# A change to a kernel

A Trainium2 kernel in Tile. Each change is traced through the code before it is run; then its result is given, and at the end why.

## The inputs

From the reference program:

~~~python
D_MODEL = 1024
BATCH = 1
SEQ = 256
DEPTH = 2
HEAD_DIM = 64
DIL_GROUPS = ((128, 1), (512, 4), (2048, 16))
DIL_HEADS_PER_GROUP = 4
DIL_HEADS = DIL_HEADS_PER_GROUP * len(DIL_GROUPS)
DIL_WIDTH = DIL_HEADS * HEAD_DIM
DIL_OUT = DIL_HEADS_PER_GROUP * HEAD_DIM
HYENA_WIDTH = 512
HYENA_ORDER = 2
HYENA_BANDS = 16
HYENA_EMB = 2 * HYENA_BANDS + 1
HYENA_HIDDEN = 64
HYENA_DECAY_MIN = -math.log(1e-2) / 1.5
HYENA_DECAY_MAX = -math.log(1e-2) / 0.3
SHORT_CONV = 3
HY_IN = (HYENA_ORDER + 1) * HYENA_WIDTH
SWA_Q_HEADS = 8
SWA_KV_HEADS = 2
SWA_RADIUS = 128
SWA_BLOCK = 128
SWA_WIDTH = SWA_Q_HEADS * HEAD_DIM
SWA_IN = (SWA_Q_HEADS + 2 * SWA_KV_HEADS) * HEAD_DIM
N_BRANCHES = 3
GATE_IN = N_BRANCHES * D_MODEL
IN_SPLITS = (3 * DIL_WIDTH, 3 * DIL_WIDTH + HY_IN, 3 * DIL_WIDTH + HY_IN + SWA_IN)
IN_WIDTH = 3 * DIL_WIDTH + HY_IN + SWA_IN + GATE_IN
ROPE_THETA = 10000.0
PEER_HEADS = 8
PEER_KEYS = 128
PEER_EXPERTS = PEER_KEYS * PEER_KEYS
PEER_QUERY = 256
~~~

The reference program's inputs, by name, type and shape:

~~~text
x: float32 [1, 256, 1024]
c: float32 [1, 1024]
w_ada: float32 [2, 1024, 6144]
b_ada: float32 [2, 6144]
w_in: float32 [2, 1024, 7680]
conv_w: float32 [2, 3, 1536]
conv_b: float32 [2, 1536]
hy_w1: float32 [2, 33, 64]
hy_b1: float32 [2, 64]
hy_w2: float32 [2, 64, 64]
hy_b2: float32 [2, 64]
hy_w3: float32 [2, 64, 2048]
hy_freq: float32 [2, 2, 64]
hy_log_decay: float32 [2, 2048]
hy_bias: float32 [2, 2, 512]
attn_sink: float32 [2, 8]
w_branch_a: float32 [2, 256, 1024]
w_branch_b: float32 [2, 512, 1024]
w_branch_c: float32 [2, 512, 1024]
w_out: float32 [2, 1024, 1024]
ln_g: float32 [2, 2, 1024]
ln_b: float32 [2, 2, 1024]
peer_wq: float32 [2, 1024, 2048]
peer_keys: float32 [2, 8, 2, 128, 128]
peer_u: float32 [2, 16384, 1024]
peer_v: float32 [2, 16384, 1024]
~~~

## The kernel

This version passes the check below. Parts that the changes do not touch are left out, as marked.

~~~python
import math
from contextlib import ExitStack
import ml_dtypes
import numpy as np
import concourse.bass as bass
from concourse import mybir
F32 = mybir.dt.float32
F32R = mybir.dt.float32r
BF16 = mybir.dt.bfloat16
F16 = mybir.dt.float16
U32 = mybir.dt.uint32
AF = mybir.ActivationFunctionType
# ... lines 13 to 16 left out
ALPHA = (2 * DEPTH) ** 0.25
LN_EPS = 1e-5
# ... lines 19 to 25 stand in the diff
PI_IN = 3.1415925
MAGIC = 12582912.0
# ... lines 28 to 31 left out
    return c1, c2, c3
class Stream:
# ... lines 34 to 86 stand in the diff
    def add(self, gen):
        self.queue.append(gen)
    def pump(self, n=1):
        for _ in range(n):
            while self.queue:
# ... lines 92 to 94 left out
                except StopIteration:
                    self.queue.pop(0)
            if not self.queue:
                return
    def half(self, i):
        if i == 2:
            self.pump()
    def each(self, i):
        self.pump()
    def drain(self):
        while self.queue:
            self.pump()
class Trunk:
    def __init__(self, tc, ctx, a, out):
# ... lines 109 to 111 left out
        self.keep = ctx.enter_context(tc.tile_pool(name="keep", bufs=1))
        self.rawp = ctx.enter_context(tc.tile_pool(name="rawp", bufs=3))
        self.hip = ctx.enter_context(tc.tile_pool(name="hip", bufs=3))
        self.wk = ctx.enter_context(tc.tile_pool(name="wk", bufs=6))
        self.sm = ctx.enter_context(tc.tile_pool(name="sm", bufs=2))
        self.pj = ctx.enter_context(tc.tile_pool(name="pj", bufs=2, space=PSUM))
        self.bgp = ctx.enter_context(tc.tile_pool(name="bgp", bufs=4, space=PSUM))
        self.st = Stream(nc, self.rawp, self.hip, 3, 2)
        self.bg = Background()
        self.stats = {}
        self.loader = nc.scalar
    def pair(self):
        t = self.pj.tile([128, 2, 512], F32, tag="pj", name="pj")
        return [t[:, 0, :], t[:, 1, :]]
    def bp(self, shape=(128, 512)):
        return self.bgp.tile(list(shape), F32, tag="bg", name="bg")
    def load(self, t, ap):
        self.loader.dma_start(out=t, in_=ap)
    def tok_mm(self, psums, xh, xl, hl, k0, nk, K, Ts=(0, 1), mid=None):
        wh, wl = hl
        wh = wh.rearrange("p (k n) -> p k n", k=nk)
        wl = wl.rearrange("p (k n) -> p k n", k=nk)
        for kk in range(nk):
            k = k0 + kk
            for T in Ts:
                if mid and (kk or T):
                    mid(2 * kk + T)
                s = slice(T * 128, T * 128 + 128)
                for j, (l, m) in enumerate(((xh, wh), (xl, wh), (xh, wl))):
                    self.nc.tensor.matmul(psums[T], l[:, k, s], m[:, kk, :],
                                          start=(k == 0 and j == 0), stop=(k == K - 1 and j == 2))
    def feat_mm(self, ps, xh, xl, hl, mid=None):
# ... lines 144 to 158 left out
        for _ in range(3):
# ... lines 160 to 162 left out
    def setup(self):
# ... lines 164 to 186 left out
        self.uh = self.keep.tile([128, 8, 256], F32R, name="uh")
        self.ul = self.keep.tile([128, 8, 256], F32R, name="ul")
# ... lines 189 to 193 left out
    def start(self):
        nc, a, st = self.nc, self.a, self.st
        with self.tc.tile_pool(name="su", bufs=5) as su:
            tiles = []
# ... lines 198 to 201 left out
            def sums(kp):
                acc = [self.wk.tile([128, 512], F32, tag="wk", name="acc0") for _ in range(2)]
# ... lines 204 to 231 left out
            acc = sums(0)
            def products(n, kp):
                self.tok_mm(pairs[n], self.uh, self.ul, st.get(("tok", 0, n, kp)), 2 * kp, 2, 8)
                self.bg.pump()
                next(loads, None)
            for kp in range(4):
# ... lines 238 to 240 left out
                if kp < 3:
                    acc = sums(kp + 1)
# ... lines 243 to 254 left out
    def plan(self):
        a, st = self.a, self.st
        n2 = (128 - N1 - NG) // 2
        for l in range(DEPTH):
            def tok(*ns):
                for n in ns:
                    for kp in range(4):
                        st.add(("tok", l, n, kp), a["wtok"][l, n, kp], "vg"[kp % 2])
            if l == 0:
                for kp in range(4):
                    for n in (5, 4):
                        st.add(("tok", l, n, kp), a["wtok"][l, n, kp], "g")
# ... lines 267 to 273 stand in the diff
            tok(6, 7, 10, 11, 8, 9)
            for b in (0, 2, 1):
                for h in range(2):
                    for i in self.br_tiles(b, h):
# ... lines 278 to 286 stand in the diff
                st.add(("u", l, i), a["u"][l, i], "g")
            vseq = self.vseq()
            for p in range(len(vseq)):
# ... lines 290 to 300 stand in the diff
            return [h]
        return [2 + (b - 1) * 4 + h * 2 + i for i in range(2)]
    def ada_load(self):
        while self.ada_next < min(self.ada_pos + 3, len(self.ada_todo)):
            i = self.ada_next
            l, j, k, h = self.ada_todo[i]
            t = self.sm.tile([128, 512], F32, tag="adaw", name="adaw", bufs=3)
# ... lines 308 to 310 left out
    def ada(self, until, most=1000):
        nc = self.nc
        while most:
# ... lines 314 to 324 left out
            if k == 0:
                self.acc = self.sm.tile([128, 512], F32, tag="acc", name="acc", bufs=1)
            acc = self.acc
# ... lines 328 to 357 left out
    def u_columns(self, sc, sh, ln):
        nc = self.nc
        if ln is not None:
            g, b = ln
            a2 = self.sm.tile([128, 8], F32, tag="a2", name="a2")
            b2 = self.sm.tile([128, 8], F32, tag="b2", name="b2")
            nc.gpsimd.tensor_tensor(out=a2, in0=g, in1=sc, op=ALU.mult)
            nc.gpsimd.tensor_tensor(out=b2, in0=b, in1=sc, op=ALU.mult)
            nc.gpsimd.tensor_tensor(out=b2, in0=b2, in1=sh, op=ALU.add)
            sc, sh = a2, b2
        self.ucol = sc, sh
    def u_part(self, T, k, pool=False):
        nc = self.nc
        sc, sh = self.ucol
        ts = slice(T * 128, T * 128 + 128)
        p = self.bp((128, 2, 128))
        t = self.wk.tile([128, 2, 128], F32, tag="wk", name="uft")
        hi, lo = self.uh[:, k:k + 2, ts], self.ul[:, k:k + 2, ts]
        for i in range(2):
# ... lines 377 to 389 stand in the diff
        if h == 0:
            self.stats[T] = self.sm.tile([128, 2, 6], F32, tag="stats", name="stats")
        sl = slice(h * 512, h * 512 + 512)
        t = self.wk.tile([128, 512], F32, tag="wk", name="nt")
        nc.vector.tensor_tensor(out=t, in0=acc, in1=self.gbc[:, sl], op=ALU.mult)
        nc.vector.scalar_tensor_tensor(out=self.x[:, T, sl], in0=self.x[:, T, sl], scalar=ALPHA, in1=t,
                                       op0=ALU.mult, op1=ALU.add)
        nc.vector.bn_stats(out=self.stats[T][:, h, :], in_=self.x[:, T, sl])
    def norm_stats(self, T):
# ... lines 399 to 404 left out
        nc.vector.tensor_scalar(out=v, in0=v, scalar1=LN_EPS, scalar2=None, op0=ALU.add)
        self.rsqrt(y, v, t)
# ... lines 407 to 414 stand in the diff
        return g[:, 0, :], g[:, 1, :]
    def scale_x(self, l, s):
        nc = self.nc
        for i, op in enumerate((ALU.mult, ALU.add)):
# ... lines 419 to 428 left out
    def filters(self, l):
        nc, a = self.nc, self.a
# ... lines 431 to 437 stand in the diff
            w2 = fp.tile([64, 64], F32, name="w2")
            self.load(w2, a["hy_w2"][l])
            col = fp.tile([64, 4], F32, name="col")
            self.load(col, a["hycol"][l])
            nt = fp.tile([128, 2], F32, name="nt")
            self.load(nt, a["negt"])
            w3 = fp.tile([64, 2048], F32, name="w3")
            ld = fp.tile([128, 2048], F32, name="ld")
            yield
            hcur, wcur = zt, w1
            for i in range(2):
# ... lines 449 to 456 stand in the diff
                nc.vector.tensor_scalar(out=rd, in0=rd, scalar1=MAGIC, scalar2=None, op0=ALU.subtract)
                for cc in (c1, c2, c3):
                    nc.vector.scalar_tensor_tensor(out=ar, in0=rd, scalar=-cc, in1=ar, op0=ALU.mult, op1=ALU.add)
                nc.vector.tensor_scalar(out=ar, in0=ar, scalar1=PI_IN, scalar2=-PI_IN, op0=ALU.min, op1=ALU.max)
                h = fp.tile([64, 256], F32, name=f"h{i}")
                nc.scalar.activation(out=h, in_=ar, func=AF.Sin)
# ... lines 463 to 466 left out
            yield
# ... lines 468 to 474 stand in the diff
                    d, o = divmod(n, 2)
# ... lines 476 to 478 left out
                    dec = hh[:, T, d, o, :]
                    nc.scalar.activation(out=dec, in_=ld[:, n * 512:n * 512 + 512], func=AF.Exp, scale=nt[:, T:T + 1])
# ... lines 481 to 485 left out
            nc.gpsimd.memset(hh[0:1, 0, 1, :, :], 0.0)
# ... lines 487 to 493 left out
            for o in range(2):
# ... lines 495 to 500 left out
                for T in range(2):
                    h0, h1 = hh[:, T, 0, o, :], hh[:, T, 1, o, :]
                    nc.gpsimd.tensor_tensor(out=su[:, T, o, :], in0=h0, in1=h1, op=ALU.add)
                    nc.gpsimd.tensor_tensor(out=h1, in0=h0, in1=h1, op=ALU.subtract)
# ... lines 505 to 510 left out
                nc.vector.tensor_reduce(out=sums[:, o, :], in_=p, op=ALU.add, axis=AX.X)
                yield
# ... lines 513 to 518 stand in the diff
                yield
            for o in range(2):
                for c in range(2):
                    src = hh[:, :, 1, o, :] if c else su[:, :, o, :]
                    self.spectrum(F[:, o, 2 * c:2 * c + 2, :], src, c)
                    yield
    def spectrum(self, out, z, c):
        nc = self.nc
        ps = [self.bp(), self.bp()]
        for P in range(2):
            nc.tensor.matmul(ps[P], self.fwd[:, P, c, :], z[:, P, :], start=True, stop=True)
        odd = self.wk.tile([128, 512], F32, tag="wk", name="odd")
# ... lines 531 to 541 left out
        t2 = self.wk.tile([128, w], F32, tag="wk", name="r2")
# ... lines 543 to 551 left out
    def rope_chunk(self, n, ps):
# ... lines 553 to 555 left out
        for T in range(2):
# ... lines 557 to 563 left out
        for T, r in enumerate(rs):
            ts = slice(T * 128, T * 128 + 128)
# ... lines 566 to 568 left out
            i0 = 0
            while i0 < w // 128:
# ... lines 571 to 584 left out
                i0 = i1
            yield
    def attention(self, l):
# ... lines 588 to 592 left out
        def scores(u):
# ... lines 594 to 624 left out
            else:
# ... lines 626 to 633 left out
                for i in range(4):
                    nc.scalar.activation(out=s[:, i, :], in_=s[:, i, :], func=AF.Exp, scale=0.125,
                                         bias=neg[:, i:i + 1], accum_out=den[:, i:i + 1])
# ... lines 637 to 685 left out
        def store():
            y, hi, lo, b, nb, qt = state.pop("out")
# ... lines 688 to 690 left out
            hi, lo = (t[:, b:b + nb, qt * 128:qt * 128 + 128] for t in (hi, lo))
# ... lines 692 to 711 left out
            t = self.wk.tile([128, 256], F32, tag="wk", name="hy")
# ... lines 713 to 720 left out
    def conv_out(self, n, t):
        nc = self.nc
        p = self.bp((128, 2, 128))
        for T in range(2):
            nc.tensor.transpose(p[:, T, :], t[:, T * 128:T * 128 + 128], self.ident)
        dst = self.z if n < 4 else self.p1
        nc.scalar.activation(out=dst[:, :, (n % 4) * 128:(n % 4) * 128 + 128], in_=p, func=AF.Copy)
    def hyena(self, l):
        nc = self.nc
        z, F, inv, Y, R, I = self.z, self.F, self.inv, self.Y, self.R, self.I
        t1, t2 = self.Yt[:, 0], self.Yt[:, 1]
        for o in range(2):
# ... lines 733 to 738 stand in the diff
            yield
            nc.vector.tensor_tensor(out=t1, in0=R, in1=fr, op=ALU.mult)
            nc.gpsimd.tensor_tensor(out=t2, in0=I, in1=fi, op=ALU.mult)
            nc.vector.tensor_tensor(out=R, in0=R, in1=fi, op=ALU.mult)
            nc.gpsimd.tensor_tensor(out=I, in0=I, in1=fr, op=ALU.mult)
            yield
            nc.vector.tensor_tensor(out=t1, in0=t1, in1=t2, op=ALU.subtract)
            yield
            nc.vector.tensor_tensor(out=Y[:, 0, :], in0=t1[:, 0, :], in1=t1[:, 1, :], op=ALU.add)
            nc.vector.tensor_tensor(out=R, in0=R, in1=I, op=ALU.add)
            nc.vector.tensor_tensor(out=Y[:, 1, :], in0=R[:, 0, :], in1=R[:, 1, :], op=ALU.subtract)
# ... lines 750 to 765 left out
            else:
                for c0 in range(0, 4, 2):
                    zt = self.wk.tile([128, 2, 256], F32, tag="wk", name="zt1")
# ... lines 769 to 773 left out
                    for c in range(2):
                        nc.scalar.activation(out=zt[:, c, :], in_=p[:, c, :], func=AF.Copy,
                                             scale=self.hb1[:, c0 + c:c0 + c + 1])
# ... lines 777 to 791 left out
        self.right = ExitStack()
# ... lines 793 to 806 left out
    def layer_loads(self, l):
# ... lines 808 to 820 left out
        if l == 0:
            it = self.wk.tile([128, 128], F32, tag="wk", name="iota32")
# ... lines 823 to 871 stand in the diff
            self.u_columns(self.adac[:, l, 1, :], self.adac[:, l, 0, :], self.lnc if l else None)
            pairs = {0: self.cross("tok", l, *self.end_experts())} if l else self.start()
            ca = ExitStack()
            ap = ca.enter_context(tc.tile_pool(name="attp", bufs=1))
# ... lines 876 to 881 left out
            scale = Background()
# ... lines 883 to 886 left out
            for n in (0, 5, 4, 1, 2, 3) if l else (5, 4, 0, 1, 2, 3):
                if n in pairs:
                    ps = pairs[n]
                else:
                    ps = self.pair()
                    for kp in range(4):
                        self.tok_mm(ps, self.uh, self.ul, self.st.get(("tok", l, n, kp)), 2 * kp, 2, 8,
                                    mid=self.bg.half)
                        self.ada((l, 4), 1)
                        self.bg.pump()
                        later.pump()
                later.drain()
                later.add(self.rope_chunk(n, ps))
# ... lines 900 to 906 stand in the diff
            self.p1 = yp.tile([128, 2, 512], F32, name="p1")
            self.p2T = yp.tile([128, 4, 256], F32, name="p2T")
            gates = {}
            def gate(b, h):
                ps = self.pair()
                for kp in range(4):
                    self.tok_mm(ps, self.uh, self.ul, self.st.get(("tok", l, 6 + 2 * b + h, kp)), 2 * kp, 2, 8,
                                mid=self.bg.half if b else self.bg.each)
                    if b == 0:
                        self.bg.pump()
                    else:
# ... lines 918 to 923 stand in the diff
            convs = []
            for n in range(12):
                p = self.pair()[0][:, 0:256]
                self.feat_mm(p, self.uh, self.ul, self.st.get(("hyd", l, n)),
                             mid=self.bg.half if n > 1 else later.half)
                if n == 1:
                    later.drain()
                    self.bg.add(self.attention(l))
                if n > 1 and convs[n - 2]:
                    self.conv_out(n - 2, convs[n - 2])
                convs.append(self.short_conv(n, p))
                if n % 2:
                    self.ada((l, 4), 1)
                self.bg.pump()
            for h in range(2):
                gate(0, h)
# ... lines 940 to 949 stand in the diff
            self.bg.add(self.hyena(l))
            ys = ((self.yah, self.yal, 2), (self.ybh, self.ybl, 4), (self.ych, self.ycl, 4))
            def branch(b):
                yh, yl, K = ys[b]
                for h in range(2):
                    ps = self.pair()
                    for i, t in enumerate(self.br_tiles(b, h)):
                        self.tok_mm(ps, yh, yl, self.st.get(("br", l, t)), 2 * i, 2, K)
                        self.ada((l, 4), 1)
                        self.bg.pump()
                        if b == 1 and h and i == 0:
                            self.merge(mg, (0, 2))
                    for T in range(2):
                        hs = slice(h * 512, h * 512 + 512)
                        g = gates[b, h][:, T, :]
                        if b == 0:
                            nc.vector.tensor_tensor(out=mg[:, T, hs], in0=ps[T], in1=g, op=ALU.mult)
                        else:
                            t = self.wk.tile([128, 512], F32, tag="wk", name="mt")
# ... lines 969 to 1008 stand in the diff
        for k in ks:
# ... lines 1010 to 1014 left out
            nc.scalar.activation(out=self.uh[:, k:k + 2, :], in_=p, func=AF.Copy)
            nc.vector.tensor_tensor(out=self.ul[:, k:k + 2, :], in0=p, in1=self.uh[:, k:k + 2, :].bitcast(F32),
                                    op=ALU.subtract)
    def u_block(self, l, i, p):
        self.feat_mm(p, self.uh, self.ul, self.st.get(("u", l, i)))
# ... lines 1020 to 1031 left out
    def select(self, sc, tp):
# ... lines 1033 to 1064 left out
        shape = [128, 2, 8, 16]
        m = tp.tile(shape, F32, name="late")
# ... lines 1067 to 1099 left out
        for _ in range(6):
            yield
        for T in range(2):
# ... lines 1103 to 1105 left out
            ts = slice(T * 128, T * 128 + 128)
# ... lines 1107 to 1113 left out
    def peer(self, l):
        nc, a, tc = self.nc, self.a, self.tc
        last = (l, 5) if l + 1 == DEPTH else (l + 1, 4)
        with ExitStack() as cx:
            pp = cx.enter_context(tc.tile_pool(name="pp", bufs=1))
            self.sel = pp.tile([128, 4, 256, 2], F16, name="sel")
            b1 = pp.tile([128, N1, 256], F32, name="b1")
            with tc.tile_pool(name="tp", bufs=1) as tp:
# ... lines 1122 to 1139 left out
                for T in range(2):
                    qn.append(self.wk.tile([128, 512], F32, tag="wk", name="qn"))
                    nc.scalar.activation(out=qn[T], in_=self.query[T], func=AF.Copy)
                def first_scores():
                    q = [self.wk.tile([128, 2, 256], F32, tag="wk", name="q") for _ in range(2)]
# ... lines 1145 to 1157 left out
                for hp in range(4, 16):
# ... lines 1159 to 1165 left out
                    q = self.wk.tile([128, 256], F32, tag="wk", name="q")
# ... lines 1167 to 1170 left out
                    if hp > 5:
                        self.bg.pump()
                score(*self.pend)
                for i in range(0, N1, 2):
                    p = self.bp((128, 2, 256))
                    for h in range(2):
                        self.u_block(l, i + h, p[:, h, :])
                        self.bg.pump(2)
# ... lines 1179 to 1187 stand in the diff
                io = self.iota.rearrange("p (i r) -> p i r", r=2).unsqueeze(1).to_broadcast(full)
                e1, e2, gh, gl = (self.sel[:, j, 8 * s:8 * s + 8, :].unsqueeze(2).to_broadcast(full) for j in range(4))
                B, A, L = (self.wk.tile([128, 8, 128], F16, tag="wk", name="hot") for _ in range(3))
# ... lines 1191 to 1193 left out
                nc.vector.tensor_tensor(out=Lv, in0=Av, in1=gl, op=ALU.mult)
                nc.vector.tensor_tensor(out=Av, in0=Av, in1=gh, op=ALU.mult)
# ... lines 1196 to 1202 stand in the diff
                if s + 1 < NG:
                    prepare(s + 1)
                A, B, L = onehot.pop(s)
                p = self.pj.tile([128, 8, 128], F32, tag="pj", name="gp")
                for i in range(8):
                    nc.tensor.matmul(p[:, i, :], B[:, i, :], A[:, i, :], start=True, stop=False)
# ... lines 1209 to 1220 stand in the diff
                self.u_block(l, N1 + s, p)
# ... lines 1222 to 1228 stand in the diff
            n2 = (128 - N1 - NG) // 2
            vseq = self.vseq()
# ... lines 1231 to 1243 stand in the diff
                    for h in range(2):
# ... lines 1245 to 1269 stand in the diff
                    scale.add(self.scale_x(l, 0))
                    if l + 1 < DEPTH:
                        self.lnc = self.ln_cols(l, 1)
                        self.open_layer(l + 1)
                        scale.add(self.layer_loads(l + 1))
            self.ada(last)
            scale.drain()
            self.loader = nc.scalar
            self.gate_row(l, 5)
    def v_mm(self, ph, pl, vh, vl, Ts, hs, start, stop):
        for T in Ts:
            s = slice(T * 128, T * 128 + 128)
            for h in hs:
                w = slice(h * 512, h * 512 + 512)
                for c, (x, v) in enumerate(((ph, vh), (pl, vh), (ph, vl))):
# ... lines 1285 to 1297 stand in the diff
        with self.tc.tile_pool(name="fin", bufs=1) as fp:
# ... lines 1299 to 1309 stand in the diff
            mr = fp.tile([128, 1], F32, name="mr")
            nc.vector.scalar_tensor_tensor(out=mr, in0=m, scalar=-1.0, in1=r, op0=ALU.mult, op1=ALU.mult)
            nc.scalar.activation(out=x, in_=x, func=AF.Identity, scale=r, bias=mr)
# ... lines 1313 to 1320 stand in the diff
                x = self.x[:, 1, s]
# ... lines 1322 to 1327 stand in the diff
        self.plan()
        for l in range(DEPTH):
            self.mixer(l)
            self.peer(l)
        self.finish()
def build(tc, a, out):
    with ExitStack() as ctx:
        t = Trunk(tc, ctx, a, out)
        with tc.manual_schedule():
            t.run()
def constants():
    f32 = np.float32
    S, HD = 256, 64
    pos = np.arange(S, dtype=f32)
    inv = np.power(f32(10000.0), -np.arange(0, HD, 2, dtype=f32) / f32(HD)).astype(f32)
    ang = pos[:, None] * inv[None, :]
    half = lambda t: np.ascontiguousarray(t.reshape(128, 2, -1)).astype(f32)
    tok = np.arange(S).reshape(128, 2).T.reshape(-1)
# ... lines 1346 to 1367 left out
def layout(i):
# ... lines 1369 to 1377 left out
    qa, ka, va, hy, qc, kc, vc, gt = np.split(w, np.cumsum([768, 768, 768, 1536, 512, 128, 128]), axis=2)
    qc = qc.reshape(L, D, 2, 4, 64).transpose(0, 1, 3, 2, 4).reshape(L, D, 512)
    tok = np.concatenate([qa, ka, qc, kc, vc, va, gt], axis=2)
# ... lines 1381 to 1419 left out
~~~

## The check

Each version is built for the chip and then run in the instruction-level simulator with its race detector on. The run must end, and the outputs must be finite and agree with the reference within bounds. A version can fail by a data race, a semaphore race, a deadlock, NaN or inf, wrong values, a read of memory that it has not written, or a refusal by the build. The simulator fills memory that was never written with NaN and refuses most reads of bytes that still belong to an earlier tile. Tile gives a tile its slot at its first write; tiles of one tag take their slots in the order in which the code first writes them, while other ready work may be reordered; a deadlock over slots is found when the kernel is built.

## Change 1, to the kernel above

~~~diff
--- before.py
+++ after.py
@@ -19,7 +19,9 @@
 NEG = -1e30
 LOWEST = -3.0e38
 N1 = 20
+NB = 48
 NG = 32
+TAIL = 5
 GATE_UNIT = 32768.0
 RSQRT_GUESS = float(0x5F3759DF)
 TWO_PI = 2.0 * math.pi
@@ -34,53 +36,59 @@
     def __init__(self, nc, raw_pool, part_pool, bufs, ahead):
         self.nc, self.raw_pool, self.part_pool = nc, raw_pool, part_pool
         self.bufs, self.ahead = bufs, ahead
-        self.items = []
-        self.pos = self.n_load = self.n_split = 0
+        self.items, self.ring = [], [0]
+        self.pos = self.n_load = self.n_split = self.free = 0
         self.raw, self.parts = {}, {}
-    def add(self, key, ap, split="v"):
-        self.items.append((key, ap, split))
+        self.hold, self.own = False, None
+    def add(self, key, ap, split="v", own=False):
+        self.items.append((key, ap, split, own))
+        self.ring.append(self.ring[-1] + (not own))
     def _load(self):
-        while self.n_load < len(self.items):
-            i = self.n_load
-            j = i - self.bufs
-            if j >= 0 and j >= (self.n_split if self.items[j][2] else self.pos):
-                return
+        while self.n_load < min(self.n_split + self.bufs, len(self.items)):
             t = self.raw_pool.tile([128, 1024], F32, tag="raw", name="raw")
-            ap = self.items[i][1]
-            self.nc.sync.dma_start(out=t[0:ap.shape[0], :], in_=ap)
-            self.raw[i] = t
+            self.nc.sync.dma_start(out=t, in_=self.items[self.n_load][1])
+            self.raw[self.n_load] = t
             self.n_load += 1
     def _split(self):
         i = self.n_split
         self._load()
         if i >= self.n_load:
             return False
-        if self.items[i][2]:
-            t = self.raw.pop(i)
-            h = self.part_pool.tile([128, 1024], F32R, tag="hi", name="hi")
-            w = self.part_pool.tile([128, 1024], F32R, tag="lo", name="lo")
-            self.nc.scalar.activation(out=h, in_=t, func=AF.Copy)
-            eng = self.nc.vector if self.items[i][2] == "v" else self.nc.gpsimd
-            eng.tensor_tensor(out=w, in0=t, in1=h.bitcast(F32), op=ALU.subtract)
-            self.parts[i] = h, w
+        _, _, eng, own = self.items[i]
+        if own:
+            if self.own is None:
+                return False
+            h, w = (self.own.tile([128, 1024], F32R, name=f"{n}{i}") for n in ("hi", "lo"))
+        else:
+            if self.ring[i] - self.bufs >= self.free:
+                return False
+            h, w = (self.part_pool.tile([128, 1024], F32R, tag=n, name=n) for n in ("hi", "lo"))
+        t = self.raw.pop(i)
+        self.nc.scalar.activation(out=h, in_=t, func=AF.Copy)
+        eng = self.nc.vector if eng == "v" else self.nc.gpsimd
+        eng.tensor_tensor(out=w, in0=t, in1=h.bitcast(F32), op=ALU.subtract)
+        self.parts[i] = h, w
         self.n_split += 1
+        self._load()
         return True
     def run(self, n=1):
         for _ in range(n):
-            if self.n_split < min(self.pos + self.bufs, len(self.items)):
+            if self.n_split < len(self.items):
                 self._split()
-    def get(self, key, ahead=None):
+    def release(self):
+        self.hold = False
+        self.free = self.ring[self.pos]
+    def get(self, key):
         i = self.pos
         assert self.items[i][0] == key, (self.items[i][0], key)
-        self.raw.pop(i - 1, None)
-        self.parts.pop(i - 1, None)
-        while self.n_split <= min(i + (self.ahead if ahead is None else ahead), len(self.items) - 1):
+        if not self.hold:
+            self.free = self.ring[i]
+        while self.n_split <= min(i + self.ahead, len(self.items) - 1):
             if not self._split():
                 assert self.n_split > i
                 break
-        self._load()
         self.pos += 1
-        return self.parts[i] if self.items[i][2] else self.raw[i]
+        return self.parts.pop(i)
 class Background:
     def __init__(self):
         self.queue = []
@@ -267,7 +275,7 @@
                 tok(0, 1, 2, 3)
             else:
                 for kp in range(4):
-                    st.add(("tok", l, 0, kp), a["wtok"][l, 0, kp], "gvgv"[kp])
+                    st.add(("tok", l, 0, kp), a["wtok"][l, 0, kp], "gvgv"[kp], True)
                 tok(5, 4, 1, 2, 3)
             for n in range(12):
                 st.add(("hyd", l, n), a["whyd"][l, n], "vg"[n % 2])
@@ -278,9 +286,9 @@
                         st.add(("br", l, i), a["wbr"][l, i], "vg"[i % 2])
             for h in range(2):
                 for kp in range(4):
-                    st.add(("out", l, h, kp), a["wout"][l, h, kp], "vg"[kp % 2])
+                    st.add(("out", l, h, kp), a["wout"][l, h, kp], "vg"[kp % 2], 4 * h + kp in (3, 4))
             for kp in range(4):
-                st.add(("wqt", l, 0, kp), a["wqt"][l, kp], "gvgv"[kp])
+                st.add(("wqt", l, 0, kp), a["wqt"][l, kp], "gvgv"[kp], True)
             for i in range(4, 16):
                 st.add(("wq", l, i), a["wq"][l, i], "g")
             for i in range(N1 + NG):
@@ -290,11 +298,12 @@
                 if p < n2:
                     for i in (2 * p, 2 * p + 1):
                         st.add(("u", l, N1 + NG + i), a["u"][l, N1 + NG + i])
-                for i in (2 * vseq[p], 2 * vseq[p] + 1):
-                    st.add(("v", l, i), a["v"][l, i])
+                for i in range(2):
+                    st.add(("v", l, 2 * vseq[p] + i), a["v"][l, 2 * vseq[p] + i],
+                           own=2 * (len(vseq) - p) - i in (TAIL, TAIL - 1))
     @staticmethod
     def vseq():
-        return [0] + list(range((N1 + NG) // 2, 64)) + list(range(N1 // 2, (N1 + NG) // 2)) + list(range(1, N1 // 2))
+        return [0] + list(range((N1 + NG) // 2, 64)) + list(range((N1 + NG) // 2 - 1, 0, -1))
     @staticmethod
     def br_tiles(b, h):
         if b == 0:
@@ -377,13 +386,12 @@
             nc.tensor.transpose(p[:, i, :], self.x[:, T, (k + i) * 128:(k + i) * 128 + 128], self.ident)
         for i in range(2):
             a, b = sc[:, k + i:k + i + 1], sh[:, k + i:k + i + 1]
-            nc.scalar.activation(out=t[:, i, :] if pool else hi[:, i, :], in_=p[:, i, :],
-                                 func=AF.Identity, scale=a, bias=b)
-            if not pool:
+            nc.scalar.activation(out=hi[:, i, :], in_=p[:, i, :], func=AF.Identity, scale=a, bias=b)
+            if pool:
+                nc.scalar.activation(out=t[:, i, :], in_=p[:, i, :], func=AF.Identity, scale=a, bias=b)
+            else:
                 nc.vector.tensor_scalar(out=t[:, i, :], in0=p[:, i, :], scalar1=a, scalar2=b,
                                         op0=ALU.mult, op1=ALU.add)
-        if pool:
-            nc.gpsimd.tensor_copy(hi, t)
         (nc.gpsimd if pool else nc.vector).tensor_tensor(out=lo, in0=t, in1=hi.bitcast(F32), op=ALU.subtract)
     def norm_part(self, T, h, acc):
         nc = self.nc
@@ -407,8 +415,9 @@
         return m[:, 0:1], y
     def norm_end(self, T):
         m, r = self.norm_stats(T)
-        self.nc.vector.tensor_scalar(out=self.x[:, T, :], in0=self.x[:, T, :], scalar1=m, scalar2=r,
-                                     op0=ALU.subtract, op1=ALU.mult)
+        for h in range(2):
+            x = self.x[:, T, h * 512:h * 512 + 512]
+            self.nc.vector.tensor_scalar(out=x, in0=x, scalar1=m, scalar2=r, op0=ALU.subtract, op1=ALU.mult)
     def ln_cols(self, l, s):
         g = self.sm.tile([128, 2, 8], F32, tag="lnc", name="lnc")
         self.load(g, self.a["lncol"][l, s])
@@ -431,7 +440,9 @@
         F = self.F
         c1, c2, c3 = two_pi_parts()
         with self.tc.tile_pool(name="fil", bufs=1, side="right") as fp:
-            zt = fp.tile([33, 256], F32, name="zt")
+            hh = fp.tile([128, 2, 2, 2, 512], F32, name="hh")
+            free = hh.rearrange("p a b c n -> p (a b c n)")
+            zt = free[0:33, 0:256]
             self.load(zt, a["zt"])
             w1 = fp.tile([33, 64], F32, name="w1")
             self.load(w1, a["hy_w1"][l])
@@ -449,8 +460,7 @@
                 p = self.bp((64, 256))
                 nc.tensor.matmul(p, wcur, hcur, start=True, stop=True)
                 yield
-                ar = fp.tile([64, 256], F32, tag="ar", name="ar")
-                rd = fp.tile([64, 256], F32, tag="rd", name="rd")
+                ar, rd = free[0:64, 256:512], free[0:64, 512:768]
                 nc.vector.tensor_scalar(out=ar, in0=p, scalar1=col[:, i:i + 1], scalar2=col[:, 2 + i:3 + i],
                                         op0=ALU.add, op1=ALU.mult)
                 nc.vector.tensor_scalar(out=rd, in0=ar, scalar1=1.0 / TWO_PI, scalar2=MAGIC, op0=ALU.mult, op1=ALU.add)
@@ -468,7 +478,6 @@
             nc.scalar.activation(out=ld, in_=ld, func=AF.Exp)
             sums = fp.tile([128, 2, 4], F32, name="sums")
             yield
-            hh = fp.tile([128, 2, 2, 2, 512], F32, name="hh")
             todo = None
             for T in range(2):
                 for n in range(4):
@@ -513,6 +522,8 @@
             nc.vector.tensor_scalar(out=sums, in0=sums, scalar1=1e-12, scalar2=None, op0=ALU.add)
             inv, tmp = (fp.tile([128, 2, 4], F32, name=n) for n in ("inv", "tmp"))
             self.rsqrt(inv, sums, tmp)
+            yield
+            yield
             yield
             for o in range(2):
                 self.spread_row(self.nb[:, o, :], inv[:, o, :])
@@ -733,6 +744,7 @@
             fr, fi = F[:, o, 0:2, :], F[:, o, 2:4, :]
             nc.vector.tensor_tensor(out=t1, in0=z, in1=self.nb[:, o:o + 1, :].to_broadcast([128, 2, 512]), op=ALU.mult)
             yield
+            yield
             self.spectrum(R, t1, 0)
             yield
             self.spectrum(I, t1, 1)
@@ -823,49 +835,45 @@
             self.load(it, a["iota"])
             self.iota = self.const.tile([128, 128], F16, name="iota")
             self.nc.gpsimd.tensor_copy(self.iota, it)
-    def cross(self, key, l, tail=(), first=(), second=()):
-        nc, st = self.nc, self.st
-        second = list(second)
-        for part in first:
-            self.norm_part(0, *part)
-        if first:
-            self.norm_end(0)
-        for i, mm in enumerate(tail):
+    def cross(self, key, l, sums, tail):
+        st = self.st
+        st.run(2)
+        for h in range(2):
+            self.norm_part(0, h, sums[0][h])
+        self.norm_end(0)
+        for mm in tail[0]:
             mm()
-            if i == 0:
-                st.run()
-        if not tail:
+        self.norm_part(1, 0, sums[1][0])
+        for mm in tail[1][:-1]:
+            mm()
+        for k in (0, 2):
+            self.u_part(0, k, True)
+        tail[1][-1]()
+        st.release()
+        self.norm_part(1, 1, sums[1][1])
+        ps = self.pair()
+        tiles = [st.get((key, l, 0, kp)) for kp in range(4)]
+        def products(T, kp):
+            self.tok_mm(ps, self.uh, self.ul, tiles[kp], 2 * kp, 2, 8, (T,))
+        products(0, 0)
+        self.u_part(0, 4, True)
+        products(0, 1)
+        self.u_part(0, 6, True)
+        self.norm_end(1)
+        products(0, 2)
+        products(0, 3)
+        for kp in range(4):
+            self.u_part(1, 2 * kp)
+            if kp:
+                products(1, kp - 1)
             st.run()
-        self.u_part(0, 0, True)
-        if len(second) > 1:
-            self.norm_part(1, *second.pop(0))
-        st.run()
-        self.u_part(0, 2, True)
-        ps = self.pair()
-        tiles = []
-        def half(T, kp):
-            if T == 0:
-                tiles.append(st.get((key, l, 0, kp), 0))
-            self.tok_mm(ps, self.uh, self.ul, tiles[kp], 2 * kp, 2, 8, (T,))
-        half(0, 0)
-        if second:
-            self.norm_part(1, *second.pop(0))
-        st.run()
-        self.u_part(0, 4, True)
-        half(0, 1)
-        if first:
-            self.norm_end(1)
-        self.u_part(0, 6, True)
-        half(0, 2)
-        self.u_part(1, 0)
-        self.u_part(1, 2)
-        for kp in range(3):
-            half(1, kp)
-            st.run()
-            if kp < 2:
-                self.u_part(1, 4 + 2 * kp)
-        self.tok_mm(ps, self.uh, self.ul, st.get((key, l, 0, 3)), 6, 2, 8)
+        products(1, 3)
+        self.ext.close()
+        st.own = None
         return ps
+    def open_own(self):
+        self.ext = ExitStack()
+        self.st.own = self.ext.enter_context(self.tc.tile_pool(name="own", bufs=1, side="right"))
     def mixer(self, l):
         nc, a, tc = self.nc, self.a, self.tc
         with ExitStack() as cx:
@@ -900,7 +908,8 @@
                 later.pump()
             self.bg.drain()
             ap = self.attp = ca.enter_context(tc.tile_pool(name="attp2", bufs=1))
-            yp = cx.enter_context(tc.tile_pool(name="yp", bufs=1, side="right"))
+            self.yp = ExitStack()
+            yp = self.yp.enter_context(tc.tile_pool(name="yp", bufs=1, side="right"))
             for n, w in (("yah", 2), ("yal", 2), ("ych", 4), ("ycl", 4)):
                 setattr(self, n, yp.tile([128, w, 256], F32R, name=n))
             self.z = yp.tile([128, 2, 512], F32, name="z")
@@ -918,6 +927,8 @@
                         self.ada((l, 4), 1)
                     if b:
                         scale.pump()
+                    if b == 2 and kp == 1:
+                        nc.scalar.activation(out=gates[0, h], in_=gates[0, h], func=AF.Sigmoid)
                 g = gates[b, h] = (yp if b == 0 else brp).tile([128, 2, 512], F32, name=f"g{b}{h}")
                 for T in range(2):
                     nc.scalar.activation(out=g[:, T, :], in_=ps[T], func=AF.Sigmoid if b else AF.Copy)
@@ -940,10 +951,12 @@
             self.bg.drain()
             ca.close()
             brp = cx.enter_context(tc.tile_pool(name="brp", bufs=1))
-            self.Y = brp.tile([128, 4, 512], F32, name="Y")
-            self.Yt = brp.tile([128, 2, 2, 512], F32, name="Yt")
-            self.R = brp.tile([128, 2, 512], F32, name="R")
-            self.I = brp.tile([128, 2, 512], F32, name="I")
+            hyb = ExitStack()
+            hy = hyb.enter_context(tc.tile_pool(name="hyb", bufs=1))
+            self.Y = hy.tile([128, 4, 512], F32, name="Y")
+            self.Yt = hy.tile([128, 2, 2, 512], F32, name="Yt")
+            self.R = hy.tile([128, 2, 512], F32, name="R")
+            self.I = hy.tile([128, 2, 512], F32, name="I")
             mg = brp.tile([128, 2, 1024], F32, name="mg")
             for n in ("ybh", "ybl"):
                 setattr(self, n, brp.tile([128, 4, 256], F32R, name=n))
@@ -969,40 +982,42 @@
                             nc.vector.tensor_tensor(out=t, in0=ps[T], in1=g, op=ALU.mult)
                             eng = nc.vector if b == 1 and h else nc.gpsimd
                             eng.tensor_tensor(out=mg[:, T, hs], in0=mg[:, T, hs], in1=t, op=ALU.add)
-            for h in range(2):
-                nc.scalar.activation(out=gates[0, h], in_=gates[0, h], func=AF.Sigmoid)
             for b in (2, 1):
                 for h in range(2):
                     gate(b, h)
             branch(0)
             branch(2)
             self.bg.drain()
+            hyb.close()
             scale.drain()
             self.ada((l, 2))
             self.gate_row(l, 2)
             self.lnc = self.ln_cols(l, 0)
             branch(1)
-            acc = [[None, None], [None, None]]
+            self.yp.close()
+            self.open_own()
+            sums = [[None, None], [None, None]]
+            tail = [[], []]
+            def products(ps, kp, t, T):
+                self.tok_mm(ps, self.uh, self.ul, t, 2 * kp, 2, 8, T)
             for h in range(2):
                 ps = self.pair()
-                acc[0][h], acc[1][h] = ps
-                mm = lambda t, kp, Ts: self.tok_mm(ps, self.uh, self.ul, t, 2 * kp, 2, 8, Ts)
-                first = 4 if h == 0 else 1
-                for kp in range(first):
+                sums[0][h], sums[1][h] = ps
+                for kp in range(4):
                     if (h, kp) == (0, 2):
                         self.merge(mg, (4, 6))
-                    mm(self.st.get(("out", l, h, kp)), kp, (0, 1))
+                    late = 4 * h + kp > 2
+                    if late and not self.st.hold:
+                        self.st.release()
+                        self.st.hold = True
+                    t = self.st.get(("out", l, h, kp))
+                    products(ps, kp, t, (0,) if late else (0, 1))
+                    if late:
+                        tail[h].append(lambda ps=ps, kp=kp, t=t: products(ps, kp, t, (1,)))
                     self.ada((l, 4), 1)
-                if h == 0:
-                    for T in range(2):
-                        self.norm_part(T, 0, acc[T][0])
             self.ada((l, 4))
             self.u_columns(self.adac[:, l, 4, :], self.adac[:, l, 3, :], self.lnc)
-            tiles = [(self.st.get(("out", l, 1, kp), 3 - kp), kp) for kp in range(1, 4)]
-            for t in tiles:
-                mm(*t, (0,))
-            self.query = self.cross("wqt", l, [lambda t=t: mm(*t, (1,)) for t in tiles],
-                                    [(1, acc[0][1])], [(1, acc[1][1])])
+            self.query = self.cross("wqt", l, sums, tail)
         self.right.close()
     def merge(self, mg, ks):
         nc = self.nc
@@ -1179,9 +1194,17 @@
                     nc.scalar.activation(out=b1[:, i:i + 2, :], in_=p, func=AF.Gelu)
                 self.bg.drain()
             self.xctx.close()
-            p2c = ExitStack()
-            p2 = p2c.enter_context(tc.tile_pool(name="p2", bufs=1))
-            b2 = p2.tile([128, 128 - N1, 256], F32, name="b2")
+            p2c, p3c = ExitStack(), ExitStack()
+            b2 = p2c.enter_context(tc.tile_pool(name="p2", bufs=1)).tile([128, NB - N1, 256], F32, name="b2")
+            b3 = p3c.enter_context(tc.tile_pool(name="p3", bufs=1)).tile([128, 128 - NB, 256], F32, name="b3")
+            def segments(i, j):
+                for t, lo, hi in ((b1, 0, N1), (b2, N1, NB), (b3, NB, 128)):
+                    m, n = max(i, lo), min(j, hi)
+                    if m < n:
+                        yield t[:, m - lo:n - lo], m, n
+            def block(i, n=1):
+                (t, _, _), = segments(i, i + n)
+                return t
             onehot = {}
             def prepare(s):
                 full = [128, 8, 64, 2]
@@ -1196,7 +1219,8 @@
                 onehot[s] = A, B, L
             def weigh(s, p):
                 n = 8 * s + 8
-                nc.vector.tensor_tensor(out=b2[:, s, 0:n], in0=p[:, 0:n], in1=b2[:, s, 0:n], op=ALU.mult)
+                t = block(N1 + s)[:, 0, 0:n]
+                nc.vector.tensor_tensor(out=t, in0=p[:, 0:n], in1=t, op=ALU.mult)
             prepare(0)
             late = None
             for s in range(NG):
@@ -1209,12 +1233,11 @@
                     nc.tensor.matmul(p[:, i, :], B[:, i, :], L[:, i, :], start=False, stop=True)
                 pr = p.rearrange("p t n -> p n t")
                 ts = slice(8 * s, 8 * s + 8)
-                nc.scalar.activation(out=b2[:, s:, ts], in_=pr[:, N1 + s:, :], func=AF.Copy, scale=1.0 / GATE_UNIT)
-                for b, i0, n in ((b1, 0, N1), (b2, N1, s)):
-                    if n:
-                        nc.vector.scalar_tensor_tensor(out=b[:, 0:n, ts], in0=pr[:, i0:i0 + n, :],
-                                                       scalar=1.0 / GATE_UNIT, in1=b[:, 0:n, ts],
-                                                       op0=ALU.mult, op1=ALU.mult)
+                for t, i, j in segments(N1 + s, 128):
+                    nc.scalar.activation(out=t[:, :, ts], in_=pr[:, i:j, :], func=AF.Copy, scale=1.0 / GATE_UNIT)
+                for t, i, j in segments(0, N1 + s):
+                    nc.vector.scalar_tensor_tensor(out=t[:, :, ts], in0=pr[:, i:j, :], scalar=1.0 / GATE_UNIT,
+                                                   in1=t[:, :, ts], op0=ALU.mult, op1=ALU.mult)
                 if late:
                     weigh(*late)
                 p = self.bp((128, 256))
@@ -1222,7 +1245,7 @@
                 n = 8 * s + 8
                 nc.scalar.activation(out=p[:, 0:n], in_=p[:, 0:n], func=AF.Gelu)
                 if n < 256:
-                    nc.scalar.activation(out=b2[:, s, n:256], in_=p[:, n:256], func=AF.Gelu)
+                    nc.scalar.activation(out=block(N1 + s)[:, 0, n:256], in_=p[:, n:256], func=AF.Gelu)
                 late = s, p
             weigh(*late)
             self.vacc, self.vlast = [self.pair(), self.pair()], []
@@ -1231,13 +1254,20 @@
             ready = {}
             scale = Background()
             def prep(pair, src):
-                h = self.wk.tile([128, 2, 256], F32R, tag="wk", name="Ph")
-                w = self.wk.tile([128, 2, 256], F32R, tag="wk", name="Pl")
+                if pair in vseq[-((TAIL + 1) // 2):]:
+                    h, w = (self.st.own.tile([128, 2, 256], F32R, name=f"P{pair}{i}") for i in range(2))
+                else:
+                    h, w = (self.wk.tile([128, 2, 256], F32R, tag="wk", name="P") for _ in range(2))
                 nc.scalar.activation(out=h, in_=src, func=AF.Copy)
                 nc.vector.tensor_tensor(out=w, in0=src, in1=h.bitcast(F32), op=ALU.subtract)
                 ready[pair] = (h, w)
             prep(0, b1[:, 0:2, :])
             for p in range(len(vseq)):
+                if p == len(vseq) - N1 // 2 + 1:
+                    p2c.close()
+                if p == len(vseq) - 6:
+                    self.bg.drain()
+                    self.open_own()
                 if p < n2:
                     i = N1 + NG + 2 * p
                     ps = self.bp((128, 2, 256))
@@ -1245,25 +1275,28 @@
                         self.u_block(l, i + h, ps[:, h, :])
                     ge = self.wk.tile([128, 2, 256], F32, tag="wk", name="ge")
                     nc.scalar.activation(out=ge, in_=ps, func=AF.Gelu)
-                    nc.vector.tensor_tensor(out=ge, in0=ge, in1=b2[:, i - N1:i - N1 + 2, :], op=ALU.mult)
+                    nc.vector.tensor_tensor(out=ge, in0=ge, in1=block(i, 2), op=ALU.mult)
                     prep(i // 2, ge)
                 elif p + 1 < len(vseq):
                     v = vseq[p + 1]
-                    prep(v, b1[:, 2 * v:2 * v + 2, :] if 2 * v < N1 else b2[:, 2 * v - N1:2 * v - N1 + 2, :])
+                    prep(v, block(2 * v, 2))
                 ph, pl = ready.pop(vseq[p])
                 for j in range(2):
                     n = 2 * p + j
                     left = 2 * len(vseq) - 1 - n
-                    vh, vl = self.st.get(("v", l, 2 * vseq[p] + j), left if left < 3 else None)
-                    if left < 3:
+                    if left == TAIL - 1:
+                        self.st.release()
+                        self.st.hold = True
+                    vh, vl = self.st.get(("v", l, 2 * vseq[p] + j))
+                    if left < TAIL:
                         self.vlast.append((ph[:, j], pl[:, j], vh, vl))
                     else:
                         self.v_mm(ph[:, j], pl[:, j], vh, vl, range(2), range(2), n == 0, False)
                         self.ada(last, 1)
                         self.bg.pump()
                         scale.pump()
-                if vseq[p] == (N1 + NG) // 2 - 1:
-                    p2c.close()
+                if p + 1 < len(vseq) and vseq[p + 1] == NB // 2:
+                    p3c.close()
                     self.new_x()
                     self.loader = nc.gpsimd
                     self.load(self.x, self.spill)
@@ -1285,13 +1318,13 @@
                     self.nc.tensor.matmul(self.vacc[T][h], x[:, s], v[:, w], start=start and c == 0,
                                           stop=stop and c == 2)
     def end_experts(self):
-        acc = self.vacc
         n = len(self.vlast)
         for h in range(2):
             for i, t in enumerate(self.vlast):
                 self.v_mm(*t, (0,), (h,), False, i == n - 1)
-        tail = [lambda i=i: self.v_mm(*self.vlast[i], (1,), range(2), False, i == n - 1) for i in range(n)]
-        return tail, list(enumerate(acc[0])), list(enumerate(acc[1]))
+        tail = [[lambda i=i, h=h: self.v_mm(*self.vlast[i], (1,), (h,), False, i == n - 1) for i in range(n)]
+                for h in range(2)]
+        return self.vacc, tail
     def finish(self):
         nc = self.nc
         l = DEPTH - 1
@@ -1299,11 +1332,11 @@
             g, b = (fp.tile([128, 1024], F32, name=n) for n in "gb")
             self.load(g, self.a["ln"][l, 1, 0].partition_broadcast(128))
             self.load(b, self.a["ln"][l, 1, 1].partition_broadcast(128))
-            tail, first, second = self.end_experts()
-            for part in first:
-                self.norm_part(0, *part)
-            for mm in tail:
-                mm()
+            sums, tail = self.end_experts()
+            for h in range(2):
+                self.norm_part(0, h, sums[0][h])
+                for mm in tail[h]:
+                    mm()
             out = self.out.rearrange("(p T) d -> p T d", T=2)
             m, r = self.norm_stats(0)
             x = self.x[:, 0, :]
@@ -1313,8 +1346,8 @@
             nc.gpsimd.tensor_tensor(out=x, in0=x, in1=g, op=ALU.mult)
             nc.gpsimd.tensor_tensor(out=x, in0=x, in1=b, op=ALU.add)
             nc.scalar.dma_start(out=out[:, 0, :], in_=x)
-            for part in second:
-                self.norm_part(1, *part)
+            for h in range(2):
+                self.norm_part(1, h, sums[1][h])
             m, r = self.norm_stats(1)
             for h in range(2):
                 s = slice(h * 512, h * 512 + 512)
@@ -1322,6 +1355,7 @@
                 nc.vector.scalar_tensor_tensor(out=x, in0=x, scalar=m, in1=g[:, s], op0=ALU.subtract, op1=ALU.mult)
                 nc.vector.scalar_tensor_tensor(out=x, in0=x, scalar=r, in1=b[:, s], op0=ALU.mult, op1=ALU.add)
                 nc.sync.dma_start(out=out[:, 1, s], in_=x)
+        self.ext.close()
         self.xctx.close()
     def run(self):
         self.setup()
~~~

### Trace

1. Hunks in order.
- Constants NB=48 and TAIL=5.
- `Stream`: `ring` counts, `free`, `hold`, `own`; `raw`/`hi`/`lo` tags keep 3 slots.
- `plan`: an own flag on tok 0, out 3/4, wqt and two v items. `vseq` counts down at its end.
- `u_part`: ACT writes `hi` directly. `norm_end` works per half.
- `filters`: `zt`, `ar`, `rd` become views of `hh`; two yields added. `hyena`: one yield.
- `cross` rewritten; `open_own` added.
- `mixer`: `yp` and `hyb` close early, gate-0 sigmoid moves, out tiles 3..7 are deferred for T=1.
- `peer`: `b2` splits into `b2`/`b3`; closes move; `P` tiles go to own; tail of five.
- `end_experts` and `finish` follow.

2. Stream, first trips. `if self.ring[i] - self.bufs >= self.free: return False` with free=0 stops ring item 3. `get` of item i sets free=ring[i], so items up to i+2 have ring number at most ring[i]+2 and pass. Item i keeps its slot: the number that reuses it is ring[i]+3, and ring[i]+3-3 >= ring[i] refuses it until the next get. `_load` keeps n_load at most n_split+3, which fits the three raw slots because `raw.pop` goes with the split. No slot is taken before its readers are written.

3. Does the out tail overrun the ring? Let out 0 have number b. Out 3 and 4 are own (`4 * h + kp in (3, 4)`), so out 5, 6, 7 are b+3, b+4, b+5. Get out 1 splits out 3 and get out 2 splits out 4, both after `self.open_own()`; the last `br` get reaches only out 1. At out 3, `release()` sets free=b+3 and hold stays. Out 7 needs b+2 < b+3: it passes. Get out 6 and out 7 split wqt 0 and 1 (own); `st.run(2)` in `cross` splits wqt 2 and 3. After `tail[1][-1]()`, release makes free=b+6. Get of wqt 2 reaches wq 4 (b+6, and b+3 < b+6). wq 4, 5, 6 fit; wq 7 is refused until a later get. The deferred matmuls are all written before slots b+3..b+5 are reused.

4. Same for experts. `2 * (len(vseq) - p) - i in (5, 4)` gives p=61,i=1 (n=123) and p=62,i=0 (n=124). `left == TAIL - 1` is 127-n=4, n=123. So the two own items are the first two of the tail, and 125..127 sit in the ring. Item 123 is first split at get 121 (p=60), and own opens at p=58. In layer 0, tok 0 kp 0/1 follow at gets 126/127; in the last layer `len(self.items)` bounds it.
`prep` puts pairs in `vseq[-3:]` = 3, 2, 1 into own, written from p=60 on. The tail's operands therefore outlive the wk rotation.

5. New index split. `vseq` is 0, 26..63, 25..1: 64 entries. For p<38, pair 26+p is `vseq[p+1]`. p=38 prepares 25, p=39 prepares 24, the last pair in `b3` (blocks 48..127); `vseq[40] == NB // 2` closes p3 at the end of p=39. `b2` holds pairs 10..23; pair 10 has index 54, prepared at p=53; p2 closes at p=55. p3 was opened last and closes first. `segments` at s=0 gives b2[0:28] and b3[0:80] for ACT, b1 for DVE. At s=28 it gives b3 for ACT and b1, b2 for DVE. At s=31 DVE also takes b3[0:3]. `block(2v, 2)` never straddles 20 or 48, both even, so the one-element unpack holds.

6. Accumulation groups. `end_experts` does T=0 for each h with stop at i=4; the tail does T=1 per h. In the mixer h=0, kp 0..2 take both T, kp 3 takes T=0 and its T=1 lambda is tail[0]; h=1 defers all four, starting with kp=0 and so `start` for T=1. Lambdas bind ps, kp, t. The sums are `sums[T][h]` in both callers: mixer by assignment, `vacc[T][h]` by `v_mm`.

7. PSUM. `pj` has two slots of two banks. In `cross`, the third pair is first written in `products(0, 0)`, after `norm_part` on all four sums. The older slot's readers are all earlier in the code, so no slot cycle. Reading `sums[1][0]` during tail[1] touches another bank.

8. Does `u_part(0, ...)` overwrite columns the tail reads? It writes `uh[:, k:k+2, 0:128]`; deferred T=1 reads 128:256. Every T=0 out matmul is written before `cross`. `u_part(1, ...)` comes after `tail[1][-1]()`. ACT writing F32R from PSUM is the form the non-pool path has; GpSimd then reads only `t` and `hi`, both SBUF, as the Trainium skill's PSUM page requires of that engine.

9. `hh` views. `zt` is elements 0..255, `ar` 256..511, `rd` 512..767, disjoint. Their values move on to tiles `h0`/`h1`, and the later `dec` writes cover all of `hh` (T, d, o). No unwritten element is read; overlap order goes through one tile.

10. Pool closings. Left of `yp` after branch(1): `yah`, `yal`, `ych`, `ycl`, `z`, `p1`, `p2T`, gates 0; branches 0 and 2 and hyena are done (`self.bg.drain()`). `hyb` closes after that drain, and only hyena reads Y, Yt, R, I. Gate 0's sigmoid runs in gate(2, 0) and gate(2, 1), before branch(0). Own sits on the right above x and `self.right`, and is closed in `cross` before `self.right.close()`, or in `finish` before `self.xctx.close()`. x must already be on the right, since `cx` of `peer` closes under it; the x tile therefore does not block p2's later close.

11. `self.bg.drain()` at p=58 comes while P of pair `vseq[58]` waits in wk (six slots). If filter steps remained, their wk tiles would be first written while P still holds its slots, since its matmuls come later; whether the six slots serve is not traced here. From p=40 to 57 there are 18 x 2 = 36 pumps for the yields of `filters`. Some yields are in left-out lines, and so is the line that queues `filters`; whether the queue is empty by then does not show. This remains open.

12. Space. Mixer: own is 6 x 8 = 48 KiB where 32 (`yp`) plus 24 (`hyb`) went. Peer at p=58: pp 24 + own 48 + 12 against the former 24 + 108. At p=39 the filter pool now coexists with b2: pp plus p2 is 52 KiB, leaving 80 of the former peak free for x, `self.right` and fil (x 8, F 16, fil about 41, and a few more). The total cannot be formed from printed lines, though it looks to fit.

13. Weighing. No certain fault appears. Two risks remain: space at p=39 (H) and wk slots at the drain (D). The riskiest new access is the deferred read of ring tiles out 5..7 and v 125..127, closed by `self.st.hold = True` with `free` frozen until `st.release()` after the last tail matmul. The forecast is a pass.

Verdict before the run: it passes the check (chance of passing: 75 in 100).

### Result

The version passed the check.

## Why change 1 passed

A near version was refused by the build:

~~~text
ValueError: Not enough space for pool "own" with 60 kb per partition, max_allocated=0 in MemoryType.SB. There was 42.5 kb per partition left
  Pool allocated at kernel.py:876
  line 1449, in kernel: build(tc, a, out)
  line 1366, in build: with ExitStack() as ctx:
~~~

From that version to this one:

~~~diff
--- before.py
+++ after.py
@@ -1195,6 +1195,6 @@
                 self.bg.drain()
             self.xctx.close()
-            b2 = cx.enter_context(tc.tile_pool(name="p2", bufs=1)).tile([128, NB - N1, 256], F32, name="b2")
-            p3c = ExitStack()
+            p2c, p3c = ExitStack(), ExitStack()
+            b2 = p2c.enter_context(tc.tile_pool(name="p2", bufs=1)).tile([128, NB - N1, 256], F32, name="b2")
             b3 = p3c.enter_context(tc.tile_pool(name="p3", bufs=1)).tile([128, 128 - NB, 256], F32, name="b3")
             def segments(i, j):
@@ -1264,4 +1264,6 @@
             prep(0, b1[:, 0:2, :])
             for p in range(len(vseq)):
+                if p == len(vseq) - N1 // 2 + 1:
+                    p2c.close()
                 if p == len(vseq) - 6:
                     self.bg.drain()
~~~

The place most likely to break is `self.open_own()` in `peer`, at p = 64 - 6 = 58.

The message's 60 kb picks out this opening in layer 0. Two own v items take 2 x 8 = 16 KiB, the four layer-1 tok 0 tiles 4 x 8 = 32, and three pairs of `P` tiles 3 x 4 = 12. The mixer's opening needs 48 and the last layer's 28.

The near version put `b2` in `cx`, so its 28 blocks of 1 KiB stayed allocated until `peer` ended. It had 42.5 left and was refused. This version puts `b2` in `p2c` and closes it at p = 64 - 10 + 1 = 55. That gives 42.5 + 28 = 70.5, so 60 fits with 10.5 over.

The early close is safe. The last pair in `b2` is pair 10, at `vseq[54]`, and `prep` copies it at p = 53. The later pairs 9 to 1 come from `b1`.

The deciding rule is that a pool must fit beside every pool still open. It comes from the message; the sizes come from the code.

On a chip. No chip run of this version is shown, and a pass in the simulator leaves that open.

The trace in hindsight. Steps 5 and 12 decided it: step 5 dates the last `b2` read (p = 53) and the close (p = 55), and step 12 sets own at 48 + 12 = 60 KiB for p = 58. Step 13 named "space at p=39" as its only space risk, while the near version met the limit at p = 58; step 12's sum there leaves out x and other live pools.

Steps 10, 11 and 12 rest partly on left-out lines: the side x is on, the number of filter yields, and the full total. The pass settles that both openings fit and that the drain at p = 58 causes no slot deadlock in the build. How many yields remain there is not shown.

To carry over. When a change opens a new pool late in a phase, add up its tiles for each caller and check which pools are still open at that line. Then check that the pool closed to make room has had its last read written.
